# A change to a kernel

A Trainium2 kernel in raw Bass. Each change is traced through the code before it is run; then its result is given, and at the end why.

## The inputs

From the reference program:

~~~python
D_MODEL = 1024
BATCH = 1
SEQ = 512
DEPTH = 1
DEC_BATCH = 8
DEC_SEQ = 1
PAST_LEN = 4096
PAGE_SIZE = 128
HEAD_DIM = 64
W_MIX = D_MODEL
W_ATT = W_MIX // 2
W_MLSTM = W_MIX - W_ATT
H_ATT = W_ATT // HEAD_DIM
H_MLSTM = W_MLSTM // HEAD_DIM
DILATIONS = ((128, 1), (512, 4), (2048, 16))
MAX_WINDOW = 2048
ATT_BLOCK = 128
ROPE_THETA = 10000.0
CONV_W = 4
MLSTM_CHUNK = 64
PEER_HEADS = 8
PEER_NKEYS = 128
PEER_EXPERTS = PEER_NKEYS * PEER_NKEYS
PEER_DKEY = 256
PEER_TOPK = 16
PEER_BLOCK = 256
PROJ_SIZES = (W_ATT, W_ATT, W_ATT, 2 * W_MLSTM, W_MLSTM, 2 * H_MLSTM, W_MLSTM)
PROJ = sum(PROJ_SIZES)
EPS = 1e-6
NEG = -1e30
kernel_name = 'hymba_dilated_mlstm_peer_step'
_drawn_inputs = setup_inputs
def setup_inputs(seed: int = 0) -> dict:
    key = jax.random.key(seed)
    ks = jax.random.split(key, 24)
    f32 = jnp.float32
    def nrm(k, shape, scale):
        return scale * jax.random.normal(k, shape, f32)
    wb = min(MAX_WINDOW, PAST_LEN)
    forget_bias = jnp.linspace(3.0, 6.0, H_MLSTM, dtype=f32)
    b_gates = jnp.concatenate([nrm(ks[8], (DEPTH, H_MLSTM), 0.1),
                               forget_bias[None, :] + nrm(ks[9], (DEPTH, H_MLSTM), 0.1)], axis=-1)
    return {
        'x_prompt': nrm(ks[0], (BATCH, SEQ, D_MODEL), 1.0),
        'x_sample': nrm(ks[1], (DEC_BATCH, DEC_SEQ, D_MODEL), 1.0),
        'cache_attn_k': nrm(ks[2], (DEPTH, DEC_BATCH, wb, H_ATT, HEAD_DIM), 1.0),
        'cache_attn_v': nrm(ks[3], (DEPTH, DEC_BATCH, wb, H_ATT, HEAD_DIM), 1.0),
        'state_mlstm_C': nrm(ks[4], (DEPTH, DEC_BATCH, H_MLSTM, HEAD_DIM, HEAD_DIM), 0.1),
        'state_mlstm_n': nrm(ks[5], (DEPTH, DEC_BATCH, H_MLSTM, HEAD_DIM), 0.1),
        'state_mlstm_m': nrm(ks[6], (DEPTH, DEC_BATCH, H_MLSTM), 0.5),
        'state_mlstm_conv': nrm(ks[7], (DEPTH, DEC_BATCH, CONV_W - 1, 2 * W_MLSTM), 1.0),
        'norm1_g': 1.0 + nrm(ks[10], (DEPTH, D_MODEL), 0.02),
        'w_in': nrm(ks[11], (DEPTH, D_MODEL, PROJ), D_MODEL ** -0.5),
        'att_qnorm_g': 1.0 + nrm(ks[12], (DEPTH, HEAD_DIM), 0.02),
        'att_knorm_g': 1.0 + nrm(ks[13], (DEPTH, HEAD_DIM), 0.02),
        'b_gates': b_gates,
        'mlstm_conv_w': nrm(ks[14], (DEPTH, CONV_W, 2 * W_MLSTM), CONV_W ** -0.5),
        'mlstm_conv_b': nrm(ks[15], (DEPTH, 2 * W_MLSTM), 0.02),
        'mlstm_norm_g': 1.0 + nrm(ks[16], (DEPTH, W_MLSTM), 0.02),
        'w_out': nrm(ks[17], (DEPTH, W_MIX, D_MODEL), W_MIX ** -0.5),
        'norm2_g': 1.0 + nrm(ks[18], (DEPTH, D_MODEL), 0.02),
        'peer_w_query': nrm(ks[19], (DEPTH, D_MODEL, PEER_HEADS * PEER_DKEY), D_MODEL ** -0.5),
        'peer_qnorm_g': 1.0 + nrm(ks[20], (DEPTH, PEER_DKEY), 0.02),
        'peer_subkeys': nrm(ks[21], (DEPTH, PEER_HEADS, 2, PEER_NKEYS, PEER_DKEY // 2), (PEER_DKEY // 2) ** -0.5),
        'peer_u': nrm(ks[22], (DEPTH, PEER_EXPERTS, D_MODEL), D_MODEL ** -0.5),
        'peer_v': nrm(ks[23], (DEPTH, PEER_EXPERTS, D_MODEL), PEER_HEADS ** -0.5),
    }
def setup_inputs(seed=0):
    import zlib
    import numpy as np
    out = dict(_drawn_inputs(seed))
    spreads = {}
    factors = {'att_qnorm_g': 7.507,
     'att_knorm_g': 2.824,
     'mlstm_norm_g': 2.905,
     'norm2_g': 3.147,
     'peer_qnorm_g': 3.573}
    for name, (base, spread) in spreads.items():
        noise = np.random.default_rng([zlib.crc32(name.encode()), seed]).standard_normal(out[name].shape)
        drawn = base * np.exp(spread * noise) if base else spread * noise
        out[name] = jnp.asarray(drawn.astype(out[name].dtype))
    for name, factor in factors.items():
        out[name] = (out[name] * factor).astype(out[name].dtype)
    return out
~~~

## The kernel

This version passes the check below. Parts that the changes do not touch are left out, as marked.

~~~python
import math
import concourse.bass as bass
from concourse import mybir
F32 = mybir.dt.float32
BF16 = mybir.dt.bfloat16
U32 = mybir.dt.uint32
ALU = mybir.AluOpType
ACT = mybir.ActivationFunctionType
AX = mybir.AxisListType
P = 128
D = 1024
KT = D // P
SEQ = 512
DB = 8
NT = SEQ + DB
HALF = NT // 2
NPT = SEQ // P
NTT = NPT + 1
H = 8
DH = 64
WID = H * DH
# ... lines 22 to 32 left out
GATED = SEQ - P
# ... lines 34 to 65 left out
AT_V = 111
AT_PREPARE = 116
def gate_pairs_at(n):
    return [pair for pair in (2 * (n - AT_GATES), 2 * (n - AT_GATES) + 1) if 0 <= pair < NPAIRS]
# ... lines 70 to 76 stand in the diff
WGROUPS = ["mqk0", "mqk1", "q", "k", "v", "mv", "mo", "wo0", "wo1", "wq0", "wq1", "wq2", "wq3"]
def rows(i):
    return P if i < NPT else DB
def queries_before(h):
# ... lines 81 to 87 stand in the diff
    u = [("n1", f) for f in range(2)]
    u += [("gg",)]
    u += [("mqk", c, f) for c in range(8) for f in range(2)] + [("rt",)]
    u += [("q", i) for i in range(NPT)] + [("qk8",)] + [(g, i) for g in ("k", "v") for i in range(NPT)]
    u += [("vm8",), ("sq",), ("sk",)]
# ... lines 93 to 95 left out
    u += [("mo", 0), ("sS",), ("mo", 1), ("sP",), ("mo", 2), ("mo", 3), ("S", *att[0]), ("S", *att[1])]
    for n in range(0, len(att), 2):
        u += [("S", *at) for at in att[n + 2:n + 4]] + [("PT", *at) for at in att[n:n + 2]]
# ... lines 99 to 117 left out
def trunk_and_peer(nc, I, O):
# ... lines 119 to 122 left out
    pa = nc.alloc_psum_tensor("psum", [P, 8, 512], F32)
# ... lines 124 to 141 left out
    def emptied(eng, key):
        n = place[key]
        eng.wait_ge(free[n % RING], n // RING + 1)
# ... lines 145 to 156 left out
    tables = put("tables", [P, 4, GATED], BF16, c0)
# ... lines 158 to 172 left out
    PTs = put("PTs", [P, 192], F32, c0 + 6912)
    dP = put("dP", [64, H], F32, c0 + 7680)
    Pd = put("Pd", [DB, H], F32, c0 + 7712)
    k0 = c0 + 4 * NT * 4
    const = put("const", [P, C_END], F32, k0)
    par = put("par", [P, P_END], F32, k0 + C_END * 4)
# ... lines 179 to 188 left out
    causal = const[:, C_CAUSAL:C_CAUSAL + P]
# ... lines 190 to 197 left out
    qrow = [put(f"qrow{b}", [P, WID], F32, hs0 + 8192 + 2048 * b) for b in range(3)]
    nM = [put(f"nM{h}", [P, SEQ], F32, B0 + 8320 + 2048 * h if h < 4 else hs0 + 2048 * (h - 4)) for h in range(H)]
# ... lines 200 to 217 left out
    dtok = put("dtok", [DB, WID], F32, C0 + 14336)
    ktok = put("ktok", [P, NPT, WID], F32, E0 + 10240)
    dm = [put(f"dm{b}", [P, NPT, P], F32, at) for b, at in enumerate((C0 + 10240, E0 + 18432))]
    F0 = E0 + 20480
    zv = put("zv", [P, NTT, WID], F32, F0)
    Cst = put("Cst", [DH + 1, H, DH], F32, F0 + 4096)
    sgo = put("sgo", [P, NTT, WID], F32, F0 + 10240)
# ... lines 225 to 315 left out
    gbank = [pa[:, 4 + b, :] for b in range(4)]
    ybank = [pa[:, m, :] for m in range(KT)]
    d_qk = nc.dram_tensor("d_qk", (2, DB, WID), F32).ap()
    d_v = nc.dram_tensor("d_v", (DB, WID), F32).ap()
    d_q = nc.dram_tensor("d_q", (DB, WID), F32).ap()
    d_n = nc.dram_tensor("d_n", (H, SEQ), F32).ap()
# ... lines 322 to 335 left out
    dve, act_o, pool_o = sems("dve_order act_order pool_order")
# ... lines 337 to 339 left out
    rope_done, new_done, kp_out, vp_out, m_out = sems("rope_done new_done kp_out vp_out m_out")
    att_exp, att_inv, att_pv, att_out = sems(
        "att_exp att_inverse att_pv att_out")
    ml_diag, ml_exp, ml_wk, ml_norm = sems("ml_diag ml_exp ml_wk ml_norm")
    q_in = [sem(f"query_row_in{b}") for b in range(3)]
    n_in = [sem(f"row_maxima_in{half}") for half in range(2)]
# ... lines 346 to 348 left out
    k_used, s_neg, s_exp, s_prob, v_weighted, v_used = sems(
        "k_used s_neg s_exp s_prob v_weighted v_used")
# ... lines 351 to 353 left out
    g_sub, g_exp, tb_done, tb_high = sems("g_sub g_exp tb_done tb_high")
    qz_zero, s_used, rank_steps, one_hot, looked = sems("qz_zero scores_used rank_steps one_hot_ranks looked_up")
    tb_made, tb_read, gl_one, gl_L, gl_mm, gl_ev = sems(
        "tb_made tb_read gl_one gl_L gl_mm gl_ev")
# ... lines 358 to 360 left out
    uhi_done, ulo_done, vhi_done, vlo_done = sems("uhi_done ulo_done vhi_done vlo_done")
# ... lines 362 to 365 left out
    t_weighed, t_added = sems("tile_weighed tile_added")
    gu_in, w_stored = ([sem(f"{n}{b}") for b in range(2)] for n in ("gates_up_in", "w_stored"))
    ww_in = [sem(f"w_in_again{b}") for b in range(WRING)]
# ... lines 369 to 375 stand in the diff
        def __init__(self, eng, order):
            self.eng, self.order, self.count = eng, order, {}
        def __call__(self, ins, signal=None):
# ... lines 379 to 382 left out
        def release(self, ins, key):
            release(ins, key)
            emptied(self.eng, key)
    ATT = [(i, h) for i in range(NPT) for h in range(H)]
    UNITS = [(h, i, P) for h in range(H) for i in range(NPT)] + [(H, NPT, DB * H)]
    TILE = [(P, H * TOPK)] * NPT + [(DB * H, TOPK)]
    LASTS = {"mqk0": ("mqk", 3, 1), "mqk1": ("mqk", 7, 1), "wo0": ("wo", 3, 1), "wo1": ("wo", 7, 1)}
    LASTS.update(q=("qk8",), k=("k", NPT - 1), v=("vm8",), mv=("mv", NPT - 1), mo=("mo", NPT - 1))
# ... lines 391 to 393 left out
    def cache_arrived(eng, m):
        loads = sum(cache_slot(n) == cache_slot(m) for n in range(m + 1))
        eng.wait_ge(kv_in[cache_slot(m)], 48 * loads)
        return kv[cache_slot(m)]
# ... lines 398 to 402 left out
    with nc.allow_non_contiguous_dma(reason="a few hundred small elements of the decode batch"), block as blk:
        @blk.sync
        def _(sp):
            for k in range(0, KT, 2):
                sp.dma_start(xT[:, k:k + 2, :], I["xT"][:, k:k + 2, :]).then_inc(x_in[k // 2], 16)
                if k == 0:
                    sp.dma_start(par[:, :], I["par"]).then_inc(par_in, 16)
# ... lines 410 to 429 left out
            def load_query(b):
                sp.dma_start(qrow[b % 3][:, :], d_q[b].partition_broadcast(P)).then_inc(q_in[b % 3], 16)
# ... lines 432 to 456 left out
            sp.wait_ge(n_in[0], 64)
# ... lines 458 to 461 left out
            def load_u(g):
                if g >= 2:
                    sp.wait_ge(ulo_done, 4 * (g - 1))
# ... lines 465 to 511 left out
            for n in range(NKEYS):
# ... lines 513 to 539 left out
                if n == NKEYS - GC - 2:
                    sp.wait_ge(ulo_done, 4 * (NG - 1))
# ... lines 542 to 554 left out
        def _(pool):
# ... lines 556 to 558 left out
            for c in range(8):
                for f in range(2):
                    emptied(pool, ("mqk", c, f))
# ... lines 562 to 572 left out
            pool.dma_start(d_n, nrow[:, 0:SEQ]).then_inc(scr_g, 16)
# ... lines 574 to 576 left out
            emptied(pool, ("sq",))
            emptied(pool, ("sk",))
            for t in range(2):
                pool.dma_start(d_qk[t], qks[t][:, :]).then_inc(scr_qk, 16)
            emptied(pool, ("vm8",))
# ... lines 582 to 598 left out
            for key in [("v", i) for i in range(NPT)] + [("vm8",)]:
                emptied(pool, key)
            pool.wait_ge(k_used, DB)
            for i in range(NPT):
                pool.dma_start(O["vp"][i], zv[:, i, :]).then_inc(vp_out, 16)
            pool.dma_start(O["vs"], zv[0:DB, NPT, :]).then_inc(vp_out, 16)
            pool.wait_ge(rope_done, 2 * NTT)
# ... lines 606 to 621 stand in the diff
            pool.dma_start(O["np"], Cst[DH:DH + 1, :, :]).then_inc(Cp_out, 16)
# ... lines 623 to 629 stand in the diff
            pool.memset(qss[:, :], 0.0)
            pool.memset(qz[:, :, :, :], 0.0)
            pool.memset(qzsq[:, :, :, :], 0.0).then_inc(qz_zero, 1)
            for s, v in ((m_out, 16), (vp_out, VP_OUT), (kp_out, KP_OUT), (Cp_out, CP_OUT), (ms_out, MS_OUT)):
                pool.wait_ge(s, v)
            for u, (h, i, r) in enumerate(UNITS):
                P4 = lambda x: x.then_inc(pool_o, 1)
                pool.wait_ge(one_hot, u + 1)
                P4(pool.tensor_copy(ixf[0:r, :, :], ixs[u % 4][0:r, :, :]))
                pool.wait_ge(pool_o, SQUARES + 5 * u + 1)
                P4(pool.tensor_tensor(picked[0:r], eq[u % 2][0:r], ixf[0:r, :, :].unsqueeze(3).to_broadcast(
                    [r, 2, TOPK, TOPK]), ALU.mult))
                for n, (src, dst) in enumerate(((picked, fold8), (fold8, fold4), (fold4, fold2))):
                    w = 8 >> n
                    pool.wait_ge(pool_o, SQUARES + 5 * u + 2 + n)
                    P4(pool.tensor_tensor(dst[0:r], src[0:r, :, 0:w, :], src[0:r, :, w:2 * w, :], ALU.add))
                pool.wait_ge(pool_o, SQUARES + 5 * u + 5)
                pool.tensor_tensor(idx[0:r, i, :, (h % H) * TOPK:(h % H + 1) * TOPK], fold2[0:r, :, 0, :],
                                   fold2[0:r, :, 1, :], ALU.add).then_inc(looked, 1)
                pool.wait_ge(looked, u + 1)
# ... lines 650 to 684 left out
        def _(act):
# ... lines 686 to 689 left out
            for k in range(KT):
                act.wait_ge(x_in[k // 2], 16)
                A(hT[:, k, :], xT[:, k, :], ACT.Copy, scale=par[:, P_G1 + k:P_G1 + k + 1]).then_inc(h_done, 1)
# ... lines 693 to 710 left out
            emptied(act, ("rt",))
            for i in range(NPT):
                bk = arrived(act, ("v", i))
                release(A(zv[:, i, :], bk[:, :], ACT.Copy, scale=token_rms[:, i:i + 1]), ("v", i))
# ... lines 715 to 718 left out
            def output_gate(i):
                bk = arrived(act, ("mo", i))
                release(A(sgo[0:rows(i), i, :], bk[0:rows(i), :], ACT.Sigmoid, scale=token_rms[0:rows(i), i:i + 1]),
                        ("mo", i))
            bk = arrived(act, ("vm8",))
            A(zv[0:DB, NPT, :], bk[0:DB, :], ACT.Copy, scale=token_rms[0:DB, NPT:NTT])
            release(A(mv1[0:DB, NPT, :, 0:DH], bk[COLT:COLT + DB, :].rearrange("p (h d) -> p h d", h=H), ACT.Copy,
                      scale=token_rms[0:DB, NPT:NTT]), ("vm8",))
# ... lines 727 to 748 left out
            def attended(i):
                act.wait_ge(att_pv, H // 2 * (i + 1))
                if i == 0:
                    act.wait_ge(v_used, NPT)
                A(mixA[:, :, i * P:(i + 1) * P], acc[i % 2][:, :].rearrange("p (c t) -> p c t", c=4), ACT.Copy
# ... lines 754 to 760 stand in the diff
                        emptied(act, ("ST", h - 2, k))
                if 0 in parts:
                    for j in range(NPT - 1):
# ... lines 764 to 769 stand in the diff
                    ins.then_inc(ml_exp, 1)
            for n, (i, h) in enumerate(ATT):
                if n in DECAYED:
                    decay(*DECAYED[n])
                emptied(act, ("S", i, h))
                if n >= 3:
                    arrived(act, ("PT", *ATT[n - 3]))
# ... lines 777 to 781 left out
                if n - 2 in TURNED:
                    key = TURNED[n - 2]
                    bk = arrived(act, key)
                    if key[0] == "kt":
                        if key[1] == 0:
                            act.wait_ge(kp_out, KP_OUT)
                        copy(key, ktok[:, key[1], :], bk[:, :])
                    elif key[0] == "aT":
# ... lines 790 to 794 left out
            emptied(act, ("aT",))
            act.wait_ge(att_out, NPT)
            def keys_decayed(h):
                b = h % 2
                act.wait_ge(ml_exp, h + 1)
                if h >= 2:
                    arrived(act, ("NC", h - 2))
                for j in range(NPT):
                    last = OJ[j] + (NPT - j) * P - 1
                    now = decays(h)[:, last:last + 1]
                    if h == 0:
                        emptied(act, ("kt", j))
                    A(wk[b][:, j, :], ktok[:, j, h * DH:(h + 1) * DH], ACT.Copy, scale=now).then_inc(ml_wk, 1)
            keys_decayed(0)
            for h in range(H):
# ... lines 810 to 813 left out
                if h == 3:
                    act.wait_ge(v_used, DB)
                    A(sgo[0:DB, NPT, :], dacc[3 * COLT:3 * COLT + DB, :], ACT.Sigmoid, scale=token_rms[0:DB, NPT:NTT]
                      ).then_inc(act_o, 1)
            for i in range(NTT):
                r = rows(i)
# ... lines 820 to 822 left out
            def queries(h, a):
                if h >= 2:
                    arrived(act, ("sc", h - 2, NPT - 1))
                m, gain = 2 * h + a, par[:, P_GQN + a:P_GQN + a + 1]
# ... lines 827 to 833 left out
            def scores_out(u):
                h, i, r = UNITS[u]
# ... lines 836 to 842 left out
            def u_high(g):
# ... lines 844 to 846 left out
                for s in range(4):
                    A(u_hi[g % 2][:, 2 * s:2 * s + 2, :], u_raw[g % 2][:, 2 * s:2 * s + 2, :], ACT.Copy
                      ).then_inc(uhi_done, 1)
# ... lines 850 to 860 left out
            def evacuate(q):
# ... lines 862 to 866 left out
                A(stage[n % 2][:, :, at:at + 4], gbank[q % 4].rearrange("p (t e) -> p e t", t=4), ACT.Copy
# ... lines 868 to 923 left out
            act.wait_ge(ulo_done, 4 * NG)
# ... lines 925 to 927 left out
        def _(v):
# ... lines 929 to 981 left out
            for j in range(CW - 1):
                do(tt(convt[:, :, j, :], cst[:, :, j, :],
                      par[:, P_CW:P_CW + 32].rearrange("p (c w) -> p c w", w=4)[:, :, j:j + 1].to_broadcast([P, KT, DB]),
                      ALU.mult))
            for c in range(KT):
                for f in range(2):
                    bk = arrived(v, ("mqk", c, f))
                    t = slice(f * HALF, (f + 1) * HALF)
# ... lines 990 to 992 left out
                w = lambda j: par[:, P_CW + 4 * c + j:P_CW + 4 * c + j + 1]
                do(ts(qkT[:, c, :], mqkT[:, c, :], w(3), par[:, P_CB + c:P_CB + c + 1], ALU.mult, ALU.add))
# ... lines 995 to 1000 left out
            def rope(z, i, gain):
                r = rows(i)
# ... lines 1003 to 1007 left out
                do(tt(z3, z3, ss.unsqueeze(2).to_broadcast([r, H, DH]), ALU.mult))
                do(tt(z3, z3, par[0:r, gain:gain + DH].unsqueeze(1).to_broadcast([r, H, DH]), ALU.mult))
                cos = cosT[0:r, i, :].unsqueeze(1).to_broadcast([r, H, 32])
                sin = sinT[0:r, i, :].unsqueeze(1).to_broadcast([r, H, 32])
# ... lines 1012 to 1015 left out
                do(tt(z3[:, :, 0:32], t3[:, :, 0:32], u3[:, :, 0:32], ALU.subtract))
# ... lines 1017 to 1023 left out
            for g, z, gain in (("q", zq, P_GQ), ("k", zk, P_GK)):
                for i in range(NTT):
                    emptied(v, (g, i) if i < NPT else ("qk8",))
                    head_stat(z[0:rows(i), i, :], rt, i)
                for i in range(NTT):
                    heads = nv[0:rows(i), i * H:(i + 1) * H]
                    do(ts(heads, heads, 1.0 / DH, token_eps1[0:rows(i), i:i + 1], ALU.mult, ALU.add))
# ... lines 1031 to 1041 left out
            for b in range(DB):
                v.wait_ge(q_in[b % 3], 16 * (b // 3 + 1))
                keys = cache_arrived(v, b)
                do(tt(kprod[:, :, :], keys[:, :, :], qrow[b % 3][:, :].unsqueeze(1).to_broadcast([P, 3, WID]), ALU.mult))
# ... lines 1046 to 1051 left out
            n0 = par[:, P_N0:P_N0 + DH]
            do(tt(col(162), col(161), par[:, P_M0:P_M0 + 1], ALU.add))
            do(tt(col(320), col(162), col(160), ALU.max))
            do(tt(col(163), col(162), col(320), ALU.subtract))
            do(tt(col(164), col(160), col(320), ALU.subtract))
            do(ts(col(165), col(320), -1.0, None, ALU.mult), ms_ready)
            scale, gain, floor = col(166), col(167), col(168)
            bc_k = lambda x: x.unsqueeze(1).to_broadcast([P, 32, DH])
# ... lines 1060 to 1085 left out
            do(tt(Ct[:, :, :], v_.unsqueeze(2).to_broadcast([P, 32, DH]), bc_k(k_), ALU.mult))
            bk = arrived(v, ("sP",))
            do(v.tensor_copy(PTs[:, :], bk[:, 0:192]))
            do.release(v.tensor_copy(Pd[:, :], bk[0:DB, 192:192 + H]), ("sP",))
            do(stt(Cs[:, :, :], Ct[:, :, :], gain, Cs[:, :, :], ALU.mult, ALU.add), ms_made)
            def weigh_values(b):
                values = cache_arrived(v, DB + b)[:, :, :].rearrange("p g (h d) -> p g h d", h=H)
                probs = PTs[:, :].rearrange("p (g b h) -> p g b h", g=3, b=DB)[:, :, b, :]
# ... lines 1094 to 1099 stand in the diff
                i, h = ATT[n]
                w = (i + 1) * P
                bk = arrived(v, ("S", i, h))
                if n >= 3:
                    v.wait_ge(att_exp, n - 2)
                release(v.tensor_tensor_reduce(Sb[n % 3][:, 0:w], bk[:, 0:w], negmask[:, 384 - i * P:SEQ], 1.0, 3e38,
                                               ALU.add, ALU.min, st[:, 312 + n % 3:313 + n % 3]), ("S", i, h))
            def inverse_sum(n):
                v.wait_ge(att_exp, n + 1)
                v.reciprocal(st[:, 36 + n % 4:37 + n % 4], st[:, 20 + n % 16:21 + n % 16]).then_inc(att_inv, 1)
            def inverse_diagonal(n):
                v.wait_ge(att_inv, 2 * n + 1)
# ... lines 1112 to 1123 stand in the diff
            inverse_diagonal(0)
            for n, (i, h) in enumerate(ATT):
                if n + 1 < len(ATT):
                    inverse_sum(n + 1)
                if n + 2 < len(ATT):
                    row_max(n + 2)
                if n + 1 < len(ATT):
                    inverse_diagonal(n + 1)
                w = (i + 1) * P
                bk = arrived(v, ("PT", i, h))
                if n >= 3:
# ... lines 1135 to 1158 stand in the diff
                    v.wait_ge(ml_exp, h + x + 1)
                    if h >= 2:
                        arrived(v, ("NC", h + x - 2))
# ... lines 1162 to 1169 left out
            def add_attention_out(m, fs=range(2)):
                for f in fs:
                    t = slice(f * HALF, (f + 1) * HALF)
# ... lines 1173 to 1175 left out
            def head_out(h):
# ... lines 1177 to 1185 left out
                    v.wait_ge(ml_wk, 2 * NPT)
                hh = hraw[:, 0:NPT, h * DH:(h + 1) * DH]
                do.release(tt(hh, num[:, :, 0:DH], den.unsqueeze(2).to_broadcast([P, NPT, DH]), ALU.mult), ("NC", h))
# ... lines 1189 to 1202 stand in the diff
                if h == 2:
                    v.wait_ge(h4_in, 16)
                    head_stat(hraw[0:DB, NPT, :], ht, NPT)
                if h == 4:
                    v.wait_ge(act_o, 2)
                    do(tt(sgo[0:DB, NPT, :], sgo[0:DB, NPT, :], par[0:DB, P_GM:P_GM + WID], ALU.mult))
# ... lines 1209 to 1212 left out
            for i in range(NTT):
                r = rows(i)
                h3 = hraw[0:r, i, :].rearrange("p (h d) -> p h d", h=H)
                ins = tt(h3, h3, ny[0:r, i * H:(i + 1) * H].unsqueeze(2).to_broadcast([r, H, DH]), ALU.mult)
                if i < NPT:
                    ins.then_inc(ml_norm, 1)
                else:
                    do(ins)
                    tt(hraw[0:r, i, :], hraw[0:r, i, :], sgo[0:r, i, :], ALU.mult).then_inc(ml_norm, 1)
            add_attention_out(KT - 1)
            for m in range(KT):
                for f in range(2):
                    t = slice(f * HALF, (f + 1) * HALF)
# ... lines 1226 to 1229 left out
                ts(hT[:, m, :], xT[:, m, :], par[:, P_G2 + m:P_G2 + m + 1], None, ALU.mult).then_inc(h2_done, 1)
# ... lines 1231 to 1235 left out
            do(v.tensor_copy(msq8[:, :, :], msq2[0:1, SEQ:NT].unsqueeze(2).to_broadcast([1, DB, H])), ms_rows)
# ... lines 1237 to 1239 left out
            for ks in (range(0, 4), range(4, KT)):
                for k in ks:
                    if k >= 4:
                        v.wait_ge(hs_done, k - 3)
                    stt(hn[k % 4][:, :], xT[:, k, :], par[:, P_G2 + k:P_G2 + k + 1], rstd2[:, :], ALU.mult, ALU.mult
# ... lines 1245 to 1248 left out
                for k in ks:
                    v.wait_ge(hhi_done, k + 1)
                    tt(h_lo[:, k, :], hn[k % 4][:, :], h_hi[:, k, :], ALU.subtract).then_inc(hs_done, 1)
# ... lines 1252 to 1258 left out
            do(v.tensor_copy(ranks16[:, :, :], iota[:, 0:TOPK].unsqueeze(2).to_broadcast([P, TOPK, TOPK])))
            def picks_of(tensor, u):
                h, i, r = UNITS[u]
                return tensor[0:r, i, (h % H) * TOPK:(h % H + 1) * TOPK]
            def first8(u, a):
                r = UNITS[u][2]
                step(("first", u, a), v.max(vals[u % 2][0:r, a, 0:8], Ssb[u % NSC][0:r, a, :]))
            def index8(u, a):
                r = UNITS[u][2]
# ... lines 1268 to 1270 left out
            def strike8(u, a):
                r = UNITS[u][2]
# ... lines 1273 to 1277 left out
            def second8(u, a):
                r = UNITS[u][2]
# ... lines 1280 to 1284 left out
            def index16(u, a):
                r = UNITS[u][2]
# ... lines 1287 to 1289 left out
            def sums(u):
                r = UNITS[u][2]
                after(("second", u, 1))
                step(("sums", u), tt(cand[0:r, :, :], vals[u % 2][0:r, 0, :].unsqueeze(2).to_broadcast([r, TOPK, TOPK]),
                                     vals[u % 2][0:r, 1, :].unsqueeze(1).to_broadcast([r, TOPK, TOPK]), ALU.add))
            def flat(u):
                return cand[0:UNITS[u][2], :, :].rearrange("p a b -> p (a b)")
# ... lines 1297 to 1299 left out
            def sum_strike8(u):
                after(("sum first", u))
                step(("sum rest", u), v.match_replace(crest[0:UNITS[u][2], :], picks_of(SC, u)[:, 0:8], flat(u), LOWEST))
            def sum_index8(u):
                step(("sum index", u), v.max_index(CI[u % 2][0:UNITS[u][2], 0:8], picks_of(SC, u)[:, 0:8], flat(u)))
            def sum_second8(u):
                after(("sum rest", u))
                step(("sum second", u), v.max(picks_of(SC, u)[:, 8:16], crest[0:UNITS[u][2], :]))
            def sum_index16(u):
                after(("sum second", u))
                step(("sum index2", u), v.max_index(CI[u % 2][0:UNITS[u][2], 8:16], picks_of(SC, u)[:, 8:16],
                                                    crest[0:UNITS[u][2], :]))
            def rank_halves(u):
                r = UNITS[u][2]
# ... lines 1314 to 1316 left out
            def rank_copy(u):
                r = UNITS[u][2]
                after(("rank2", u))
                step(("ranks", u), v.tensor_copy(abf[0:r, :, :], abu[0:r, :, :]))
            def rank_rows(u):
                r = UNITS[u][2]
                after(("ranks", u))
                if u >= 2:
                    v.wait_ge(looked, u - 1)
                tt(eq[u % 2][0:r, :, :, :], abf[0:r, :, :].unsqueeze(2).to_broadcast([r, 2, TOPK, TOPK]),
                   ranks16[0:r, :, :].unsqueeze(1).to_broadcast([r, 2, TOPK, TOPK]), ALU.is_equal).then_inc(one_hot, 1)
            def u_low(g, s):
                v.wait_ge(uhi_done, g * 4 + s + 1)
                tt(u_lo[g % 2][:, 2 * s:2 * s + 2, :], u_raw[g % 2][:, 2 * s:2 * s + 2, :],
                   u_hi[g % 2][:, 2 * s:2 * s + 2, :], ALU.subtract).then_inc(ulo_done, 1)
            for u in range(len(UNITS) + 2):
                a, c, d = u < len(UNITS), 0 <= u - 1 < len(UNITS), 0 <= u - 2
                if a:
                    emptied(v, ("sc", *UNITS[u][0:2]))
                    if u >= 4:
                        v.wait_ge(looked, u - 3)
# ... lines 1338 to 1369 left out
                if u in U_LOW_AT:
                    g, s = U_LOW_AT[u]
                    u_low(g, s)
                    u_low(g, s + 1)
            emptied(v, ("mt",))
# ... lines 1375 to 1384 left out
            def per_head(stat, i):
                r, n = TILE[i]
                return stat[0:r, i * H:i * H + n // TOPK].unsqueeze(2).to_broadcast([r, n // TOPK, TOPK])
            for i in range(NTT):
                sc3 = by_head(SC, i)
                step(("lessmax", i), tt(by_head(gt, i), sc3, sc3[:, :, 0:1].to_broadcast([TILE[i][0], TILE[i][1] // TOPK, TOPK]),
                                        ALU.subtract))
# ... lines 1392 to 1404 left out
            for i in range(NTT):
                after(("share", i))
                ins = tt(by_head(gt, i), by_head(gt, i), per_head(nv, i), ALU.mult)
                if i < NPT - 1:
                    ins.then_inc(tb_done, 1)
                else:
# ... lines 1411 to 1427 stand in the diff
            sdo(v.tensor_tensor_reduce(t_tmp[:, 1, :], ident, iota, 1.0, float(EXTRA), ALU.mult, ALU.add, t_who[:, :]))
            sdo(ts(t_tmp[:, 0, :], second, float(KEPT), t_who[:, :], ALU.mult, ALU.add))
            sdo(stt(t_arow[:, XSLOTS:TSLOTS], first, float(KEPT * P), t_tmp[:, 0, :], ALU.mult, ALU.add))
# ... lines 1431 to 1437 left out
            tail = slice(P - COLT, P)
# ... lines 1439 to 1462 left out
            sdo(stt(s_tmp[:, 0, :], s_tmp[:, 0, :], float(P * GC), s_tmp[:, 1, :], ALU.mult, ALU.add))
            sdo(stt(s_vrow, second, float(GC), s_tmp[:, 0, :], ALU.mult, ALU.add))
            sdo(v.tensor_copy(seld2[0:n64, :], seld))
# ... lines 1466 to 1471 stand in the diff
            keys = keys2[:, :, :].unsqueeze(1).to_broadcast([P, 4, P, 2])
            def gate_rows(u):
                each = lambda row: tables[:, row, 8 * u:8 * u + 8].rearrange(
                    "p (q t) -> p q t", q=4).unsqueeze(2).to_broadcast([P, 4, P, 2])
# ... lines 1476 to 1483 left out
            def v_low(g, s):
# ... lines 1485 to 1487 left out
                tt(v_lo[g % 2][:, s, :], v_raw[g % 2][:, s, :], v_hi[g % 2][:, s, :], ALU.subtract).then_inc(vlo_done, 1)
# ... lines 1489 to 1498 left out
            def w_low_up(i):
                g, c = EARLY + i // GC, i % GC
                v.wait_ge(whi_done, i + 1)
                tt(w_up[g % 2][:, 1, c, :], w_f[i % 2][:, :], w_up[g % 2][:, 0, c, :], ALU.subtract).then_inc(wlo_done, 1)
# ... lines 1503 to 1507 left out
            def early_rest(e):
                v.wait_ge(act_o, 2 + e + 1)
                tt(w_early[e % 3][:, 1, :, :], a_early[e % 2][:, :, :], w_early[e % 3][:, 0, :, :], ALU.subtract
# ... lines 1511 to 1565 left out
        def _(pe):
# ... lines 1567 to 1576 left out
            halves = [slice(0, HALF), slice(HALF, NT)]
# ... lines 1578 to 1642 left out
            token_tile("mo", 0)
# ... lines 1644 to 1648 left out
            token_tile("mo", 1)
# ... lines 1650 to 1654 left out
            def decode_values(b):
                pe.wait_ge(v_weighted, b + 1)
# ... lines 1657 to 1663 left out
            token_tile("mo", 2)
# ... lines 1665 to 1674 left out
            def values(n):
# ... lines 1676 to 1709 left out
            for n, (i, h) in enumerate(ATT):
# ... lines 1711 to 1719 left out
                if n % 2 == 0 and n >= 2:
                    values(n - 2)
                if n - 1 in TURNED:
                    turned(TURNED[n - 1])
            values(len(ATT) - 2)
            def decay_scores(h, ks):
                for k, js in ((k, js) for k, js in enumerate(((0,), (1, 3), (2,))) if k in ks):
                    bks = [claim(pe, ("ST", h + x, k)) for x in range(2)]
                    for j in js:
                        w, at = (NPT - j) * P, 3 * P if j == 3 else 0
                        for x in range(2):
                            ps = slice(64 * x, 64 * x + 64)
# ... lines 1732 to 1743 left out
            def numerators(h):
                b = h % 2
                bk = claim(pe, ("NC", h))
                for k in range(3):
                    emptied(pe, ("ST", h, k))
                if h == 0:
                    for i in range(NPT):
                        emptied(pe, ("mv", i))
# ... lines 1752 to 1758 left out
            emptied(pe, ("mA",))
# ... lines 1760 to 1775 left out
            for i in range(NTT):
                r = rows(i)
# ... lines 1778 to 1782 left out
            for i in range(NTT):
                emptied(pe, ("mM", i))
# ... lines 1785 to 1798 left out
            for h in range(H):
                for g, a in queries_before(h):
                    query(g, a)
                    if (g, a) == (0, 0):
                        for f in range(2):
                            bk = claim(pe, ("n2", f))
                            if f == 0:
                                pe.wait_ge(pool_o, SQUARES)
# ... lines 1807 to 1813 left out
                for m in (2 * h, 2 * h + 1):
                    for f in range(2):
                        emptied(pe, ("wq", m, f))
# ... lines 1817 to 1823 left out
                for i in range(NPT):
                    t = slice(i * P, (i + 1) * P)
# ... lines 1826 to 1830 left out
            for a in range(2):
                product(bk[0:64, a * P:(a + 1) * P], [(qz[:, a, h, :], skT[:, 2 * h + a, :]) for h in range(H)])
            product(bk[0:64, 256:257], [(qzsq[:, a, h, :], ones[:, 0:1]) for a in range(2) for h in range(H)],
# ... lines 1834 to 1845 stand in the diff
                mm.then_inc(a_made, 1)
            def transposed_tables():
                pe.wait_ge(looked, len(UNITS))
                for i in range(NPT - 1):
                    pe.wait_ge(tb_done, i + 1)
                    for x, src in enumerate((idx[:, i, 0, :], idx[:, i, 1, :], gt[:, i, :])):
                        mm = turn(gbank[i][:, x * P:(x + 1) * P], src, P)
                    mm.then_inc(tb_made, 1)
            def gates(q):
# ... lines 1855 to 1859 left out
                for t in range(4):
                    for part in range(2):
                        pair = 2 * (q % 2) + t // 2
                        mm = pe.matmul(gbank[q % 4][:, t * P:(t + 1) * P], oneR[u % PRING][:, pair, :, t % 2],
                                       gateL[u % PRING][:, part, pair, :, t % 2], start=(part == 0), stop=(part == 1))
                mm.then_inc(gl_mm, 1)
            for i in range(NPT - 3, NPT):
                emptied(pe, ("sc", H - 1, i))
            emptied(pe, ("sc", H, NPT))
# ... lines 1869 to 1925 left out
def kernel(x_prompt, x_sample, cache_attn_k, cache_attn_v, state_mlstm_C, state_mlstm_n, state_mlstm_m,
# ... lines 1927 to 1938 left out
    at = dict(q=0, k=WID, v=2 * WID, mqk0=3 * WID, mqk1=4 * WID, mv=5 * WID, mo=6 * WID + 16)
# ... lines 1940 to 1949 left out
    par = np.zeros((P, P_END), np.float32)
    par[:, P_G1:P_G1 + 8] = np.asarray(norm1_g)[0].reshape(KT, P).T
    par[:, P_G2:P_G2 + 8] = np.asarray(norm2_g)[0].reshape(KT, P).T
    par[:, P_GQN:P_GQN + 2] = np.asarray(peer_qnorm_g)[0].reshape(2, P).T
    par[:, P_CW:P_CW + 32] = np.asarray(mlstm_conv_w)[0].reshape(CW, KT, P).transpose(2, 1, 0).reshape(P, 32)
    par[:, P_CB:P_CB + 8] = np.asarray(mlstm_conv_b)[0].reshape(KT, P).T
    par[:, P_GQ:P_GQ + DH] = np.asarray(att_qnorm_g)[0]
    par[:, P_GK:P_GK + DH] = np.asarray(att_knorm_g)[0]
    par[:, P_GM:P_GM + WID] = np.asarray(mlstm_norm_g)[0]
    par[0:H, P_BG8:P_BG8 + 2] = np.asarray(b_gates)[0].reshape(2, H).T
    par[:, P_M0] = np.repeat(np.asarray(state_mlstm_m)[0].reshape(-1), 2)
# ... lines 1961 to 1981 left out
    I = {n: nc.dram_tensor(f"in_{n}", a.shape, mb.dt.from_np(a.dtype), kind="ExternalInput").ap() for n, a in ins.items()}
# ... lines 1983 to 1996 left out
~~~

## The check

Each version is built for the chip and then run in the instruction-level simulator with its race detector on. The run must end, and the outputs must be finite and agree with the reference within bounds. A version can fail by a data race, a semaphore race, a deadlock, NaN or inf, wrong values, a read of memory that it has not written, or a refusal by the build. The simulator fills memory that was never written with NaN and refuses most reads of bytes that still belong to an earlier tile.

## Change 1, to the kernel above

~~~diff
--- before.py
+++ after.py
@@ -70,7 +70,8 @@
 def early_at(n, lag):
     e = n - AT_EARLY - lag
     return e // GC if e >= 0 and e % GC == 0 and e // GC < EARLY else None
-U_LOW_AT = {17: (0, 0), 18: (0, 2), 22: (1, 0), 23: (1, 2), 25: (2, 0), 26: (2, 2), 29: (3, 0), 30: (3, 2), 33: (4, 0), 34: (4, 2)}
+RANKED = 5
+U_LOW_AT = {17: (0, 0), 18: (0, 2), 22: (1, 0), 23: (1, 2), 25: (2, 0), 26: (2, 2), 27: (3, 0), 28: (3, 2), 33: (4, 0), 34: (4, 2)}
 C_IDENT, C_IOTA, C_MASK, C_CAUSAL, C_COS, C_SIN, C_SEL, C_SELH, C_COL, C_END = 0, 128, 256, 768, 896, 1056, 1216, 1224, 1232, 1296
 P_G1, P_G2, P_GQN, P_CW, P_CB, P_GQ, P_GK, P_GM, P_BG8, P_M0, P_N0, P_END = (
     0, 8, 16, 18, 50, 58, 122, 186, 698, 700, 701, 768)
@@ -81,7 +82,7 @@
     if h == 0:
         return [(0, 0), (0, 1)]
     return ([(1, 0)] if h == 1 else []) + [(h, 1)] + ([(h + 1, 0)] if h + 1 < H else [])
-DIAGONAL, DECAYED = {26: 0, 27: 1}, {28: (0, [0]), 29: (0, [1]), 30: (1, [0]), 31: (1, [1])}
+DECAYED = {28: (0, [0]), 29: (0, [1]), 30: (1, [0]), 31: (1, [1])}
 DECODED = {1: 2, 4: 3, 13: 4, 16: 5, 19: 6, 22: 7}
 TURNED = {8: ("kt", 0), 12: ("kt", 1), 16: ("kt", 2), 20: ("kt", 3), 24: ("aT",), 28: ("mA",)}
 def psum_plan():
@@ -369,7 +370,8 @@
     t_row_in = [sem(f"tile_row_in{b}") for b in range(TROWS)]
     t_dots_in = [sem(f"tile_dots_in{b}") for b in range(DOTS)]
     y_out = sem("y_out")
-    SQUARES = KT - 1
+    GAINS = NPT
+    SQUARES = GAINS + KT - 1
     MOVED = (2 + HALVES * H) * 16
     CONV_OUT, KP_OUT, VP_OUT, MS_OUT, CP_OUT, SML_IN = 3 * 16, (NPT + 1) * 16, (NPT + 1) * 16, 3 * 16, 2 * 16, 9 * 16
     class Ordered:
@@ -606,16 +608,42 @@
             for i in range(NPT):
                 pool.dma_start(O["kp"][i], zk[:, i, :]).then_inc(kp_out, 16)
             pool.dma_start(O["ks"], zk[0:DB, NPT, :]).then_inc(kp_out, 16)
+            emptied(pool, ("sP",))
+            pool.wait_ge(v_weighted, 4)
+            for b in range(4, DB):
+                values = cache_arrived(pool, DB + b)[:, :, :].rearrange("p g (h d) -> p g h d", h=H)
+                probs = PTs[:, :].rearrange("p (g b h) -> p g b h", g=3, b=DB)[:, :, b, :]
+                pool.tensor_tensor(values, values, probs.unsqueeze(3).to_broadcast([P, 3, H, DH]), ALU.mult
+                                   ).then_inc(v_weighted, 1)
+            for i in range(GAINS):
+                emptied(pool, ("mo", i))
+                pool.tensor_tensor(sgo[:, i, :], sgo[:, i, :], par[:, P_GM:P_GM + WID], ALU.mult).then_inc(pool_o, 1)
+            def load_maxima(h):
+                pool.dma_start(nM[h][:, :], d_n[h].partition_broadcast(P)).then_inc(n_in[h // 4], 16)
+            def diagonal(h):
+                pool.wait_ge(n_in[h // 4], 64)
+                if h >= 2:
+                    pool.wait_ge(ml_exp, h - 1)
+                pool.tensor_tensor(dm[h % 2][:, :, :], nM[h][:, :].rearrange("p (j t) -> p j t", j=NPT),
+                                   causal.unsqueeze(1).to_broadcast([P, NPT, P]), ALU.add).then_inc(ml_diag, 1)
             pool.wait_ge(par_in, 32)
             pool.wait_ge(v_used, DB)
-            for h in range(H):
-                if h == 4:
-                    emptied(pool, ("S", *ATT[-1]))
-                pool.dma_start(nM[h][:, :], d_n[h].partition_broadcast(P)).then_inc(n_in[h // 4], 16)
+            for h in range(4):
+                load_maxima(h)
+            pool.wait_ge(kp_out, KP_OUT)
+            diagonal(0)
+            diagonal(1)
+            emptied(pool, ("S", *ATT[-1]))
+            for h in range(4, H):
+                load_maxima(h)
+            diagonal(2)
+            diagonal(3)
             pool.wait_ge(ml_wk, 2 * NPT)
             for k in range(3):
                 emptied(pool, ("ST", 1, k))
             pool.dma_start(hraw[0:DB, NPT, :], d_h.rearrange("(b x) v -> b x v", b=DB)).then_inc(h4_in, 16)
+            for h in range(4, H):
+                diagonal(h)
             for h in range(H):
                 emptied(pool, ("NC", h))
             pool.dma_start(O["Cp"].rearrange("h v k -> v h k"), Cst[0:DH, :, :]).then_inc(Cp_out, 16)
@@ -623,7 +651,7 @@
             for m in range(1, KT):
                 pool.wait_ge(sq2_done, m + 1)
                 if m > 1:
-                    pool.wait_ge(pool_o, m - 1)
+                    pool.wait_ge(pool_o, GAINS + m - 1)
                 pool.tensor_tensor(sq2sum[:, :], sq2sum[:, :] if m > 1 else sq2T[:, 0, :], sq2T[:, m, :], ALU.add
                                    ).then_inc(pool_o, 1)
             arrived(pool, ("wo", 7, 1))
@@ -754,7 +782,7 @@
                   ).then_inc(att_out, 1)
             def decay(h, parts=range(2)):
                 act.wait_ge(n_in[h // 4], 64)
-                act.wait_ge(ml_diag, h + 1)
+                emptied(act, ("aT",))
                 if h >= 4:
                     act.wait_ge(ml_wk, NPT * (h - 1))
                     for k in range(3):
@@ -764,6 +792,7 @@
                         A(decays(h)[:, OJ[j] + P:OJ[j] + (NPT - j) * P], nM[h][:, (j + 1) * P:SEQ], ACT.Exp,
                           bias=st[:, 48 + j * H + h:49 + j * H + h])
                 if 1 in parts:
+                    act.wait_ge(ml_diag, h + 1)
                     for j in range(NPT):
                         ins = A(decays(h)[:, OJ[j]:OJ[j] + P], dm[h % 2][:, j, :], ACT.Exp,
                                 bias=st[:, 48 + j * H + h:49 + j * H + h])
@@ -1094,6 +1123,9 @@
                 tt(values, values, probs.unsqueeze(3).to_broadcast([P, 3, H, DH]), ALU.mult).then_inc(v_weighted, 1)
             for b in range(4):
                 weigh_values(b)
+            emptied(v, ("vm8",))
+            do(tt(dtok[:, :].rearrange("p (h d) -> p h d", h=H), zv[0:DB, NPT, :].rearrange("p (h d) -> p h d", h=H),
+                  Pd[:, :].unsqueeze(2).to_broadcast([DB, H, DH]), ALU.mult))
             v.wait_ge(ms_out, MS_OUT)
             do(ts(negmask[:, :], maskt, -1.0, None, ALU.mult))
             def row_max(n):
@@ -1112,12 +1144,6 @@
                 if n >= 4:
                     arrived(v, ("PT", *ATT[n - 4]))
                 ts(inv_sum[n % 4][:, :], ident, st[:, 36 + n % 4:37 + n % 4], None, ALU.mult).then_inc(att_inv, 1)
-            def diagonal(h):
-                v.wait_ge(n_in[h // 4], 64)
-                if h >= 2:
-                    v.wait_ge(ml_exp, h - 1)
-                do(tt(dm[h % 2][:, :, :], nM[h][:, :].rearrange("p (j t) -> p j t", j=NPT),
-                      causal.unsqueeze(1).to_broadcast([P, NPT, P]), ALU.add), ml_diag)
             row_max(0)
             row_max(1)
             inverse_sum(0)
@@ -1135,24 +1161,11 @@
                     v.wait_ge(att_pv, (n - 3) // 2 + 1)
                 release(v.tensor_copy(PTb[n % 3][:, 0:i + 1, :], bk[:, 0:w].rearrange("p (j t) -> p j t", j=i + 1)),
                         ("PT", i, h))
-                if n % 3 == 0 and 4 <= n // 3 + 1 < DB:
-                    weigh_values(n // 3 + 1)
                 if n == 3 * DB + 1:
                     v.wait_ge(v_used, DB)
-                    new3 = zv[0:DB, NPT, :].rearrange("p (h d) -> p h d", h=H)
-                    do(tt(dtok[:, :].rearrange("p (h d) -> p h d", h=H), new3,
-                          Pd[:, :].unsqueeze(2).to_broadcast([DB, H, DH]), ALU.mult))
                     for g in range(3):
                         do(tt(dtok[:, :], dtok[:, :], dacc[COLT * g:COLT * g + DB, :], ALU.add),
                            new_done if g == 2 else None)
-                if n in DIAGONAL:
-                    if DIAGONAL[n] == 0:
-                        v.wait_ge(kp_out, KP_OUT)
-                    diagonal(DIAGONAL[n])
-                if i == 1 and h < NPT:
-                    emptied(v, ("mo", h))
-                    gate = sgo[0:rows(h), h, :]
-                    do(tt(gate, gate, par[0:rows(h), P_GM:P_GM + WID], ALU.mult))
             v.wait_ge(conv_out, CONV_OUT)
             def scores_decayed(h):
                 for x in range(2):
@@ -1189,14 +1202,14 @@
                 do(tt(ht[:, 0:NPT * DH].rearrange("p (i d) -> p i d", i=NPT), hh, hh, ALU.mult))
                 do(v.tensor_reduce(nv[:, h:NPT * H:H], ht[:, 0:NPT * DH].rearrange("p (i d) -> p i d", i=NPT),
                                    AX.X, ALU.add))
+                if h == 0:
+                    v.wait_ge(pool_o, GAINS)
                 do(tt(hh, hh, sgo[:, 0:NPT, h * DH:(h + 1) * DH], ALU.mult))
             for h in range(0, H, 2):
                 if h >= 2:
                     scores_decayed(h)
                     add_attention_out(h - 1)
                 if h + 2 < H:
-                    diagonal(h + 2)
-                    diagonal(h + 3)
                     add_attention_out(h)
                 head_out(h)
                 head_out(h + 1)
@@ -1411,17 +1424,9 @@
                     step("gathered gates", ins)
             for s in range(4):
                 u_low(6, s)
-            for i in range(NPT - 1):
-                t = slice(i * P, (i + 1) * P)
-                bk = gbank[i]
-                v.wait_ge(tb_made, i + 1)
-                v.tensor_copy(tables[:, 2, t], bk[:, 2 * P:3 * P]).then_inc(tb_high, 1)
-                v.tensor_copy(tables[:, 0, t], bk[:, 0:P])
-                v.tensor_copy(tables[:, 1, t], bk[:, P:2 * P])
-                v.wait_ge(tb_high, i + 1)
-                tt(tables[:, 3, t], bk[:, 2 * P:3 * P], tables[:, 2, t], ALU.subtract).then_inc(tb_read, 1)
             n64 = DB * H
             after("gathered gates")
+            v.wait_ge(looked, len(UNITS))
             sdo = Ordered(v, s_steps)
             first, second = idx[:, NPT - 1, 0, :], idx[:, NPT - 1, 1, :]
             sdo(v.tensor_copy(t_gate[:, XSLOTS:TSLOTS], gt[:, NPT - 1, :]))
@@ -1466,6 +1471,15 @@
             sdo(v.tensor_copy(t_gate[0:n64, 0:SSLOTS], s_gate[:, 0:SSLOTS]))
             sdo(v.tensor_copy(t_arow[0:n64, 0:SSLOTS], s_arow[:, 0:SSLOTS]))
             sdo(v.tensor_copy(t_vrow[0:n64, 0:SSLOTS], s_vrow[:, 0:SSLOTS]), s_rows_set)
+            for i in range(NPT - 1):
+                t = slice(i * P, (i + 1) * P)
+                bk = gbank[i]
+                v.wait_ge(tb_made, i + 1)
+                v.tensor_copy(tables[:, 2, t], bk[:, 2 * P:3 * P]).then_inc(tb_high, 1)
+                v.tensor_copy(tables[:, 0, t], bk[:, 0:P])
+                v.tensor_copy(tables[:, 1, t], bk[:, P:2 * P])
+                v.wait_ge(tb_high, i + 1)
+                tt(tables[:, 3, t], bk[:, 2 * P:3 * P], tables[:, 2, t], ALU.subtract).then_inc(tb_read, 1)
             v.wait_ge(tb_read, NPT - 1)
             v.wait_ge(hs_done, KT)
             do(v.tensor_copy(keys2[:, :, :], iota.unsqueeze(2).to_broadcast([P, P, 2])))
@@ -1834,12 +1848,14 @@
                     ("sc", H, NPT))
             def up(n):
                 g, c = n // GC, n % GC
-                if c == 0:
+                if c == 0 and g >= RANKED:
                     pe.wait_ge(ulo_done, g * 4 + 4)
                 if n >= 2:
                     pe.wait_ge(a_gelu, n - 1)
                 for k in range(KT):
                     for x, (w, hs) in enumerate(((u_hi, h_hi), (u_hi, h_lo), (u_lo, h_hi))):
+                        if c == 0 and g < RANKED and k % 2 == 0 and x != 1:
+                            pe.wait_ge(ulo_done if x else uhi_done, g * 4 + k // 2 + 1)
                         for f in range(2):
                             mm = pe.matmul(upair[n % 2][:, f, 0:HALF], w[g % 2][:, k, c * P:(c + 1) * P],
                                            hs[:, k, halves[f]], start=(k == 0 and x == 0), stop=(k == KT - 1 and x == 2))
~~~

### Trace

1. Hunks in order.
 - `U_LOW_AT`: group 3 moves from units 29/30 to 27/28; `RANKED = 5` is new.
 - `DIAGONAL` goes; `DECAYED` stays.
 - `SQUARES` becomes `GAINS + KT - 1` = 4 + 7 = 11 (semaphore `pool_o`).
 - Pool queue: takes value weighing b = 4..7 (`kv`, `PTs`, `v_weighted`), four gate products (`sgo`, `pool_o`), and all eight diagonals (`dm`, `nM`, `ml_diag`), with the `nM` loads regrouped.
 - Pool squares wait on `GAINS + m - 1`.
 - ScalarE `decay`: the `ml_diag` wait moves into part 1; `emptied(act, ("aT",))` is added.
 - VectorE: the `dtok` product moves ahead of attention; weighing, diagonals and gate products go; head 0 waits `pool_o >= GAINS`.
 - Gate-table copies (`tables`, `gbank`, `tb_read`) move behind the `sdo` block, which gains a `looked` wait.
 - PE `up`: waits per pair of k for groups below 5.

2. Can `v_weighted` be met by the wrong increment? VectorE increments for b = 0..3. Pool runs `pool.wait_ge(v_weighted, 4)` before its first product, so values 5..8 come only from Pool, after 1..4. PE's `pe.wait_ge(v_weighted, b + 1)` at b=3 needs 4 (VectorE), at b=4 needs 5 (Pool's first). The two sets cannot mix.

3. Are the operands there for Pool? `cache_arrived(pool, DB + b)` waits `kv_in[slot]` at 48 per load of that slot. `PTs` is copied under `do` before the release of "sP", and the value 4 lies behind it too. The output is in place, `[P, 3, H, DH]`, all SBUF. GpSimd cannot touch PSUM, and neither of these operands is there. Each core handles its own partitions, so no cross-core read arises.

4. Does moving the weighing stall something Pool must do first? In front of it stand `rope_done` at 2*NTT, the `kp`/`vp` stores, and "sP". All these precede attention on their producers. PE needs b=4 at n=13 (`DECODED`), and Pool waits on nothing from attention before b=4. The loads for b=4..7 follow the freeing of slots by earlier `decode_values`; b=3 is at n=4 and needs only VectorE's fourth increment. Pool then waits `v_used >= DB`, as before, after its own fourth increment of `v_weighted`. No cycle shows.

5. Gate products: `emptied(pool, ("mo", i))` follows ScalarE's release on the Sigmoid that writes `sgo[:, i, :]`. The second operand is `par[:, P_GM...]`, and `pool.wait_ge(par_in, 32)` stands below this loop. Is the read of `par` unordered? ScalarE's `A(hT..., scale=par[...])` opens its stream and VectorE's earlier decode code reads `par`; the products come after their releases of "mo" and "sP". Those engines' own waits on `par_in` are not among the printed lines, but the chain from them to Pool is semaphores throughout. `causal` in `const` is read only after the `par_in` wait of 32.

6. Reader of the products: `head_out(0)` runs `v.wait_ge(pool_o, GAINS)` in front of the multiply by `sgo[:, 0:NPT, ...]`. Pool's first four `pool_o` increments are these products. Squares: m=1 raises it to 5; m=2 waits 4+1=5; m=7 waits 10 and raises it to 11. PE's `pool_o >= SQUARES` is 11; lookup u=0 raises to 12 and waits `SQUARES + 1` = 12. The counts agree. The removed "mo" waits on VectorE are covered by this chain.

7. Diagonals. h=0,1: `n_in[0] >= 64`, `kp_out >= KP_OUT`, then `ml_diag` 1, 2. `dm[1]` is at E0+18432, right after `ktok` (8192 bytes from E0+10240); the store wait is retained. h=2 waits `ml_exp >= 1`, so decay(0) has read `dm[0]`; h=7 waits `ml_exp >= 6`, so decay(5) has read `dm[1]`. The write-after-read is closed at each step.

8. Can Pool and ScalarE lock? decay(0) part 1 is at n=29 and needs only diagonal 0. Diagonals 2 and 3 sit behind the last "S" release and need `ml_exp` 1 and 2, both made at n=29 and 31. The `hraw` load waits `ml_wk >= 8` and "ST" of head 1; keys_decayed(1) needs `ml_exp >= 2`, and `scores_decayed(0)` needs 1 and 2. Diagonals 4..7 come next, while decay(4) waits `ml_wk >= 12` and `ml_diag >= 5`. VectorE's `h4_in` wait at h=2 depends on none of diagonals 4..7. The order is acyclic in the printed lines.

9. decay part 0 no longer waits `ml_diag`. It reads `nM`, covered by `n_in`. The new `emptied(act, ("aT",))` waits for the release of the "aT" transpose, which ScalarE handles at n=26, before decay at n=28. That transpose's source is in left-out lines.

10. `dtok` early: its inputs are `Pd` (under `do.release`) and `zv[0:DB, NPT, :]`, closed by the new `emptied(v, ("vm8",))`, whose release rides ScalarE's following ACTIVATE on a FIFO queue. The partial sums in `dacc` are still read after `v_used >= DB`. The open question is bytes C0+14336..C0+16384: this write now precedes the `ms_out` wait and the `v_used` wait. The earlier tenants of C0 are in left-out lines, so no overlap can be shown.

11. Table copies. `sdo` reads `idx` and formerly inherited completion of the lookups through `tb_made`; `v.wait_ge(looked, len(UNITS))` replaces that. `gt` is covered by `after("gathered gates")`. The copies keep their own waits, and `v.wait_ge(tb_read, NPT - 1)` still stands before `keys2`. Could the `sdo` block wait on PE work queued behind `tb_read`? The printed `sdo` lines are VectorE operations only; lines 1439-1462 are left out and cannot settle it.

12. `up`: c=0, k=0 waits `uhi_done >= 4g+1` at x=0 and `ulo_done >= 4g+1` at x=2; k=6 waits 4g+4 on both. Slice s holds k=2s and 2s+1, so odd k is covered, and x=1 reuses `u_hi`. At c>0 all four are in. Group 5 keeps the whole wait. The slot reuse still comes through ScalarE, since `u_low` waits `uhi_done`.

13. Group 3 at 27/28: `u_low(3, s)` needs `uhi_done >= 13+s`. load_u(3) needs `ulo_done >= 8`, met at units 22/23. The order of group slices is unchanged, only two units earlier. ScalarE's exact placement of `u_high(3)` is left out; nothing printed makes it wait on units 28 or later.

14. Forecast: the moved waits are each replaced. The riskiest new access is the early `dtok` write; its sources are closed by `emptied(v, ("vm8",))`, but its bytes rest on an unseen layout. The next risk is a stall around units 27/28 or the reordered tables. No printed line yields a fault, so a pass is the likelier result.

Verdict before the run: it passes the check (chance of passing: 69 in 100).

### Result

The version passed the check. It also gave the right result on a Trainium2 chip.

## Why change 1 passed

A near version failed with a data race:

~~~text
RaceCondition: Single-core race (core 0)
READ(idx_208) without proper synchronization with prior op WRITE(idx_208) which is Pool instruction #268, but this READ is only synchronized with Pool instructions through #262.
Prior Instruction I-1469 :  PL TensorTensor wait:S[pool_order]>=171 out=[dt.float32@idx_208_set+880:[[1280, 128], [128, 2], [1, 16]]] in=[dt.float32@fold2_215_set:[[64, 128], [32, 2], [1, 16]], dt.float32@fold2_215_set+16:[[64, 128], [32, 2], [1, 16]]] op=AluOpType.add  update:S[looked_up]++1
[cut]
~~~

From that version to this one:

~~~diff
--- before.py
+++ after.py
@@ -1427,4 +1427,5 @@
             n64 = DB * H
             after("gathered gates")
+            v.wait_ge(looked, len(UNITS))
             sdo = Ordered(v, s_steps)
             first, second = idx[:, NPT - 1, 0, :], idx[:, NPT - 1, 1, :]
~~~

The easiest break is the `sdo` block's read of `idx`. The `tb_made` copy loop used to stand before it. PE's `transposed_tables` runs `pe.wait_ge(looked, len(UNITS))` before any `tb_made`, so VectorE's `tb_made` waits carried completion of all 33 lookups to `first, second = idx[:, NPT - 1, ...]`. The loop now follows the block, and the added `v.wait_ge(looked, len(UNITS))` takes over.

The near version lacks exactly that line. Its named write waits `pool_order` 171 = 11 + 5·31 + 5, which is unit 31 (head 7, tile 3). The element offset agrees: 3·256 + 7·16 = 880, inside the slice `idx[:, NPT - 1]`.

The strongest wait on `looked` printed for VectorE before the block is `v.wait_ge(looked, u - 1)` in `rank_rows`; at u=32 it asks for 31, which covers the units through 30 and not unit 31. Each unit has six Pool compute instructions, so #268 − 6 = #262, the last one the message calls synchronized. The message does not print the reader; it is likely the first `sdo` operation using `first` or `second`.

The deciding rule comes from the message and the code: a cross-engine read needs a wait that covers the producing instruction. `after("gathered gates")` follows VectorE's own steps and did not cover unit 31.

The trace in hindsight. The forecast was right. Step 11 decided it: it saw that `sdo` had inherited the lookups through `tb_made`, and that the `looked` wait replaces this. The final step nevertheless ranked the early `dtok` write as riskiest, ahead of this place.



Steps 4, 5, 9, 10, 11, 12 and 13 leaned partly on left-out lines: cache slot loads, the engines' first `par_in` waits, the "aT" source, the tenants of C0, the unseen `sdo` lines, and the placement of `u_high`. The pass settles for the simulator that none of these races or locks, and the chip run gave the right result.

To carry over. When a block of copies with its waits is moved behind other work on the same engine, list what the later readers inherited from those waits; here the `tb_made` wait also ordered the `idx` reads, and a direct wait on `looked` for the full unit count had to replace it.
